# A change to a kernel

A Trainium2 kernel in Tile. Each change is traced through the code before it is run; then its result is given, and at the end why.

## The inputs

From the reference program:

~~~python
D_MODEL = 1024
BATCH = 1
SEQ = 256
DEPTH = 2
CHUNK = 64
Q_BLOCK = 128
ATTN_HEADS = 4
ATTN_WIDTH = D_MODEL // 2
ATTN_HEAD_DIM = ATTN_WIDTH // (2 * ATTN_HEADS)
POOL_WINDOWS = (2, 4, 8, 16)
POOL_GROUPS = len(POOL_WINDOWS)
POOL_WIDTH = D_MODEL // 4
POOL_GROUP_DIM = POOL_WIDTH // POOL_GROUPS
LRU_WIDTH = D_MODEL // 4
LRU_BLOCKS = 4
LRU_BLOCK_DIM = LRU_WIDTH // LRU_BLOCKS
LRU_C = 8.0
CONV_WIDTH = 4
MIX_WIDTH = ATTN_WIDTH + POOL_WIDTH + LRU_WIDTH
IN_WIDTH = 3 * ATTN_WIDTH + POOL_WIDTH + 2 * LRU_WIDTH
IN_SPLITS = (ATTN_WIDTH, 2 * ATTN_WIDTH, 3 * ATTN_WIDTH,
             3 * ATTN_WIDTH + POOL_WIDTH, 3 * ATTN_WIDTH + POOL_WIDTH + LRU_WIDTH)
D_FF = ((8 * D_MODEL // 3 + 127) // 128) * 128
N_EXPERTS = 8
TOP_K = 2
MOE_BLOCK = 256
LN_EPS = 1e-5
HEAD_NORM_EPS = 1e-5
kernel_name = 'hybrid_diffattn_pool_rglru_moe_deepnorm'
~~~

The reference program's inputs, by name, type and shape:

~~~text
x: float32 [1, 256, 1024]
w_in: float32 [2, 1024, 2304]
w_out: float32 [2, 1024, 1024]
attn_lambda: float32 [2, 4, 64]
attn_subln_g: float32 [2, 128]
pool_w: float32 [2, 4, 64, 64]
pool_scale: float32 [2, 256]
conv_w: float32 [2, 4, 256]
conv_b: float32 [2, 256]
lru_wa: float32 [2, 4, 64, 64]
lru_ba: float32 [2, 256]
lru_wi: float32 [2, 4, 64, 64]
lru_bi: float32 [2, 256]
lru_lambda: float32 [2, 256]
ln1_g: float32 [2, 1024]
ln1_b: float32 [2, 1024]
ln2_g: float32 [2, 1024]
ln2_b: float32 [2, 1024]
ffn_w_gate: float32 [1, 1024, 2816]
ffn_w_up: float32 [1, 1024, 2816]
ffn_w_down: float32 [1, 2816, 1024]
router_w: float32 [1, 1024, 8]
moe_w_gate: float32 [1, 8, 1024, 2816]
moe_w_up: float32 [1, 8, 1024, 2816]
moe_w_down: float32 [1, 8, 2816, 1024]
~~~

## The kernel

This version passes the check below. Parts that the changes do not touch are left out, as marked.

~~~python
import math
from contextlib import ExitStack, contextmanager
import concourse.bass as bass
from concourse import mybir
from concourse._compat import with_exitstack
from concourse.masks import make_identity
F32 = mybir.dt.float32
F32R = mybir.dt.float32r
I32 = mybir.dt.int32
AF = mybir.ActivationFunctionType
ALU = mybir.AluOpType
AX = mybir.AxisListType
PSUM = bass.MemoryType.PSUM
P = 128
T = 256
NT = T // P
D = 1024
KD = D // P
DEPTH = 2
HEADS = 4
HD = 64
ATT = 512
LRU_C = 8.0
DFF = 2816
NE = 8
LN_EPS = 1e-5
HEAD_EPS = 1e-5
ALPHA = (2.0 * DEPTH) ** 0.25
NEG = -1.0e30
# ... lines 30 to 43 stand in the diff
    return bass.AP(tensor=ap.tensor, offset=ap.offset + offset, ap=[[0, P], [1, n]])
@with_exitstack
def trunk(ctx, tc, x, w_in, w_out, col_params, row_params, block_params,
          ln1_g, ln1_b, ln2_g, ln2_b, ffn_w_gate, ffn_w_up, ffn_w_down,
          router_w, moe_w_gate, moe_w_up, moe_w_down, out):
    nc = tc.nc
    vec, act, gp, pe = nc.vector, nc.scalar, nc.gpsimd, nc.tensor
    tiny = ctx.enter_context(tc.tile_pool(name="tiny", bufs=1))
    edge = ctx.enter_context(tc.tile_pool(name="edge", bufs=1, side="right"))
    const = ctx.enter_context(tc.tile_pool(name="const", bufs=1))
    rawp = ctx.enter_context(tc.tile_pool(name="rawp", bufs=RAW_BUFS))
    splitp = ctx.enter_context(tc.tile_pool(name="splitp", bufs=SPLIT_BUFS))
    dense = ctx.enter_context(ExitStack())
    mid = dense.enter_context(tc.tile_pool(name="mid", bufs=1))
    midt = dense.enter_context(tc.tile_pool(name="midt", bufs=1))
    mixing = dense.enter_context(ExitStack())
    split2 = mixing.enter_context(tc.tile_pool(name="split2", bufs=SPLIT2_BUFS, side="right"))
    mid2 = mixing.enter_context(tc.tile_pool(name="mid2", bufs=1, side="right"))
    odd2 = mixing.enter_context(tc.tile_pool(name="odd2", bufs=1, side="right"))
    accp = dense.enter_context(tc.tile_pool(name="accp", bufs=4, space=PSUM))
    mmp = dense.enter_context(tc.tile_pool(name="mmp", bufs=3, space=PSUM))
    tpp = dense.enter_context(tc.tile_pool(name="tpp", bufs=1, space=PSUM))
    rings = [rawp] * RAW_BUFS
    splits = [splitp] * SPLIT_BUFS + [split2] * SPLIT2_BUFS
# ... lines 68 to 73 stand in the diff
            pool = rings[taken[0] % len(rings)]
            taken[0] += 1
        raw = pool.tile(shape, F32, tag="raw", name="raw")
        return raw
    def split_tiles(shape):
        pool = splits[parted[0] % len(splits)]
        parted[0] += 1
        hi = pool.tile(shape, F32R, tag="hi", name="hi")
        lo = pool.tile(shape, F32R, tag="lo", name="lo")
        return hi, lo
    def weight(src, halves=False):
# ... lines 85 to 91 stand in the diff
            hi, lo = split_tiles([P, na // 2, nb])
            act.copy(hi, raw[:, s, :])
            with after(hold.pop(0) if len(hold) > 1 else hold[0]):
                last_lo[:] = [vec.tensor_sub(lo, raw[:, s, :], hi.bitcast(F32))]
            parts += [(hi[:, i, :], lo[:, i, :]) for i in range(na // 2)]
        return parts
    def part(w, s):
        return w[0][:, s], w[1][:, s]
    def cols(w, c0, n):
        return w[:, c0:c0 + n].rearrange("(k p) n -> p k n", p=P)
    def rows(w, k0, n):
        return w[k0 * P:(k0 + n) * P, :].rearrange("(k p) n -> p k n", p=P)
    def split_to(hi, lo, src):
        return act.copy(hi, src), vec.tensor_sub(lo, src, hi.bitcast(F32))
    @contextmanager
    def after(*instructions):
        with ExitStack() as st:
            for i in instructions:
                if i is not None:
                    st.enter_context(tc.issue_after(i.ins))
            yield
    def mm3(ps, lhs, rhs, first, last):
        (lh, ll), (rh, rl) = lhs, rhs
        pe.matmul(ps, lh, rh, start=first, stop=False)
        pe.matmul(ps, ll, rh, start=False, stop=False)
        return pe.matmul(ps, lh, rl, start=False, stop=last)
    x_nat = const.tile([P, NT, D], F32, tag="x_nat", name="x_nat")
# ... lines 119 to 121 left out
    base = {nm: 16 + 4 * i for i, nm in enumerate(("conv_b", "ba", "bi", "lam", "psc"))}
# ... lines 123 to 137 left out
    def rsqrt(dst, src, scale, eps, n):
        gp.tensor_scalar(dst, src, float(scale), float(eps), op0=ALU.mult, op1=ALU.add)
        gp.tensor_tensor(dst, dst, expo[:, :n], op=ALU.pow)
    def layer_norm(ln, xs, dst, g_t, b_t):
        st = ln.tile([P, 2, 6], F32, tag="st", name="st", bufs=2)
        for n in range(2):
            vec.bn_stats(st[:, n, :], xs[:, n * 512:(n + 1) * 512])
# ... lines 145 to 148 left out
        for n in range(2):
            s = slice(n * 512, (n + 1) * 512)
            vec.scalar_tensor_tensor(dst[:, s], xs[:, s], mv[:, 0:1], g_t[:, s], op0=ALU.subtract, op1=ALU.mult)
            last = vec.scalar_tensor_tensor(dst[:, s], dst[:, s], rs, b_t[:, s], op0=ALU.mult, op1=ALU.add)
        return last
    def transposed_split(src, hi, lo, t, spare=False):
        for h in range(2):
            pool, tag = (accp, "acc") if spare else (mmp, "mm") if h else (tpp, "tp")
            tp = pool.tile([P, 4, P], F32, tag=tag, name="tp")
            for k in range(4):
                turned = pe.transpose(tp[:, k, :], src[:, (4 * h + k) * P:(4 * h + k + 1) * P], ident)
            s = (slice(None), slice(4 * h, 4 * h + 4), slice(t * P, (t + 1) * P))
            last = split_to(hi[s], lo[s], tp)
        return turned, last
    def gb(g, b, l, g_b=None):
        if g_b is None:
            g_b = raw_tile([P, 2, D])
        nc.sync.dma_start(g_b[:, 0, :], bcast_rows(g, l * D, D))
        nc.sync.dma_start(g_b[:, 1, :], bcast_rows(b, l * D, D))
        return g_b[:, 0, :], g_b[:, 1, :]
    def new_xT():
        return (const.tile([P, KD, T], F32R, tag="xh", name="xh"), const.tile([P, KD, T], F32R, tag="xl", name="xl"))
    def project(src, c0, w=None):
        w = w or weight(cols(src, c0, 256))
        ps = mmp.tile([P, 2, T], F32, tag="mm", name="mm")
        for c in range(2):
            s = slice(c * P, (c + 1) * P)
            for k in range(KD):
                mm3(ps[:, c, :], part(w[k], s), (xT[0][:, k, :], xT[1][:, k, :]), k == 0, k == KD - 1)
        return ps
    def project_rows(ps, w, t):
        tok = slice(t * P, (t + 1) * P)
# ... lines 181 to 188 left out
    def tmp(i, shape, name):
        tile = (odd2 if i in (0, 3, 4, 6, 7) else mid2).tile(shape, F32, tag="t%d" % i, name=name)
# ... lines 191 to 194 left out
    for g, w in enumerate((2, 4, 8, 16)):
        s = slice((g % 2) * 64, (g % 2) * 64 + 64)
# ... lines 197 to 202 left out
    def load_params():
        for j in range(2):
            s = slice(j * 64, (j + 1) * 64)
# ... lines 206 to 211 left out
    def params():
        tp = tpp.tile([P, 4, P], F32, tag="tp", name="tp")
        pe.transpose(tp[:, 0, 0:NPAR], par_rows, ident[0:NPAR, 0:NPAR])
        vec.tensor_copy(par, tp[:, 0, 0:NPAR])
# ... lines 216 to 218 left out
        act.activation(sp["t"], sp["a"], AF.Exp, scale=-1.0)
# ... lines 220 to 224 left out
        for n in (15, 13, 11, 9, 7, 5, 3):
            vec.scalar_tensor_tensor(sp["p"], sp["p"], 1.0 / n, sp["q"], op0=ALU.add, op1=ALU.mult)
        vec.scalar_tensor_tensor(sp["p"], sp["p"], 1.0, sp["s"], op0=ALU.add, op1=ALU.mult)
        vec.tensor_scalar(sp["t"], lamc, -1.0, 0.0, op0=ALU.mult, op1=ALU.max)
        vec.scalar_tensor_tensor(sp["p"], sp["p"], 2.0, sp["t"], op0=ALU.mult, op1=ALU.add)
        vec.tensor_scalar_mul(clam, sp["p"], -LRU_C)
    def row_forms():
# ... lines 232 to 234 left out
        vec.reduce_sum(lvs, lvp, axis=AX.X)
        lve = midt.tile([P, DEPTH, 2], F32, tag="ms1", name="lve")
        act.activation(lve, lvs, AF.Exp)
        for l in range(DEPTH):
            lam_init = 0.8 - 0.6 * math.exp(-0.3 * l)
            vec.scalar_tensor_tensor(negl[:, l:l + 1], lve[:, l, 1:2], -lam_init, lve[:, l, 0:1],
                                     op0=ALU.add, op1=ALU.subtract)
            vec.tensor_scalar_mul(gsub[:, l, :], gsub[:, l, :], 1.0 - lam_init)
    def acc_banks():
        return [[accp.tile([P, 512], F32, tag="acc", name="acc") for n in range(2)] for t in range(NT)]
    def rows_times(pa, t, lhs, w, first, last):
        tok = slice(t * P, (t + 1) * P)
        for n in range(2):
            s = slice(n * 512, (n + 1) * 512)
            for k in range(2):
                mm = mm3(pa[t][n], (lhs[0][:, k, tok], lhs[1][:, k, tok]), part(w[k], s), first and k == 0, last and k == 1)
        return mm
    def residual_norm(pa, g_t, b_t, t):
        xs = mid.tile([P, D], F32, tag="pr1%d" % t, name="xs")
        for n in range(2):
            s = slice(n * 512, (n + 1) * 512)
            vec.scalar_tensor_tensor(xs[:, s], x_nat[:, t, s], ALPHA, pa[t][n], op0=ALU.mult, op1=ALU.add)
        return layer_norm(midt, xs, x_nat[:, t, :], g_t, b_t)
    def mixer(l, mixT, then, upcoming):
        S = {}
# ... lines 260 to 263 left out
        def project_values():
            if l == 0:
                return project_first_values()
            w = list(begun)
            for t in range(NT):
# ... lines 269 to 273 left out
                act.copy(v[:, t, :], ps.rearrange("p a b -> p (a b)"))
        def project_first_values():
            nc.sync.dma_start(x_nat[:, 0, :], x[0:P, :])
            warm = tpp.tile([P, 4, P], F32, tag="tp", name="warm")
            for _ in range(WARM):
                pe.transpose(warm[:, 0, :], ident, ident)
            ps = [mmp.tile([P, 2, 256], F32, tag="mm", name="mm") for t in range(NT)]
            _, split = transposed_split(x_nat[:, 0, :], *xT, 0, True)
# ... lines 282 to 285 left out
            _, split = transposed_split(x_nat[:, 1, :], *xT, 1, True)
# ... lines 287 to 338 left out
        def recurrent_gelu():
            xg = S["xg"]
# ... lines 341 to 346 left out
            vec.scalar_tensor_tensor(gl, gl, 0.5, S["hs"], op0=ALU.mult, op1=ALU.mult)
# ... lines 348 to 355 left out
                    pt = accp.tile([P, hpb, ke], F32, tag="acc", name="sc")
# ... lines 357 to 361 left out
        def softmax(b):
# ... lines 363 to 368 left out
            for h0, m, pt in sc:
# ... lines 370 to 373 left out
                for j in range(hpb):
                    act.activation(pr[m][:, h0 + j, :], pt[:, j, :], AF.Exp, bias=nm[:, m, h0 + j:h0 + j + 1],
                                   scale=HD ** -0.5, accum_out=rs[:, m, h0 + j:h0 + j + 1])
# ... lines 377 to 412 left out
        def heads(b):
            pr, rs = S["pr", b]
            pT = mid2.tile([P, NT, HEADS, P], F32, tag="pT", name="pT")
            for kt in range(b + 1):
                tp = tpp.tile([P, HEADS, P], F32, tag="tp", name="tp")
# ... lines 418 to 444 left out
        def turn_heads(b):
            tok = slice(b * P, (b + 1) * P)
            tp = tpp.tile([P, HEADS, P], F32, tag="tp", name="tp")
# ... lines 448 to 505 left out
        g_t, b_t = gb(ln1_g, ln1_b, l, const.tile([P, 2, D], F32, tag="xl", name="g_b") if l == DEPTH - 1 else None)
        blocks = (0, 2, 4)
        ws = [S.pop(("wo", k0), None) or weight(rows(w_out[l], k0, 2)) for k0 in blocks]
# ... lines 509 to 511 left out
        for t in range(NT):
# ... lines 513 to 517 left out
            normed = residual_norm(pa, g_t, b_t, t)
        then(1, normed, None)
    def ffn_piece(i):
        return weight(cols((ffn_w_gate, ffn_w_up)[i % 2][0], 256 * (i // 2), 256))
    def dense_ffn(then):
        NCH = DFF // 256
        hTs = {}
        def hT_tile(j):
            ht = mid2.tile([P, 2, 2, T], F32R, tag=("qT", "kT", "v", "pT")[j % 4], name="hT")
            hTs[j] = (ht[:, 0, :, :], ht[:, 1, :, :])
            return hTs[j]
        def up_part(j):
            pg = project(ffn_w_gate[0], 256 * j)
            sg = tmp(j % 2, [P, 2, T], "sg")
            act.activation(sg, pg, AF.Silu)
            pu = project(ffn_w_up[0], 256 * j)
            vec.tensor_mul(sg, pu, sg)
            split_to(*hT_tile(j), sg)
        def rows_part():
            ws = list(begun)
            for t in range(NT):
                for j in range(2):
                    ps = mmp.tile([P, 2, 256], F32, tag="mm", name="mm")
                    for i in (2 * j, 2 * j + 1):
                        if len(ws) == i:
                            ws.append(ffn_piece(i))
                        mm = project_rows(ps[:, i % 2, :], ws[i], t)
# ... lines 545 to 547 left out
        def rows_h(t, j, ps):
            hT = hT_tile(j) if t == 0 else hTs[j]
            sg = tmp(2 + 2 * j + t, [P, 2, P], "sg")
            act.activation(sg, ps[:, 0, :].rearrange("p (a b) -> p a b", a=2), AF.Silu)
            vec.tensor_mul(sg, ps[:, 1, :].rearrange("p (a b) -> p a b", a=2), sg)
            tp = tpp.tile([P, 2, P], F32, tag="tp", name="tp")
            for k in range(2):
                pe.transpose(tp[:, k, :], sg[:, k, :], ident)
            tok = slice(t * P, (t + 1) * P)
            split_to(hT[0][:, :, tok], hT[1][:, :, tok], tp)
        rows_part()
        pa = acc_banks()
        for j in range(2, NCH):
            up_part(j)
            if j < NCH - 1:
                w = weight(rows(ffn_w_down[0], 2 * (j - 2), 2))
                for t in range(NT):
                    rows_times(pa, t, hTs[j - 2], w, j == 2, False)
        g_t, b_t = gb(ln2_g, ln2_b, 0)
        js = range(NCH - 3, NCH)
        ws = [weight(rows(ffn_w_down[0], 2 * j, 2)) for j in js]
        begun[:] = [weight(cols(w_in[1], 2 * ATT + 256 * i, 256)) for i in range(2)]
        begun_lo = last_lo[0]
        mm = None
        for t in range(NT):
            for j, w in zip(js, ws):
                if t > 0 and j == js[-1]:
                    mm = then(0, normed, begun_lo) or mm
                with after(mm if t > 0 else None):
                    mm = rows_times(pa, t, hTs[j], w, False, j == NCH - 1)
            normed = residual_norm(pa, g_t, b_t, t)
# ... lines 579 to 586 left out
    def turn_next(t, normed, begun_lo):
        if t == 0:
            xT_next[:] = new_xT()
            with after(begun_lo):
                turned, split = transposed_split(x_nat[:, 0, :], *xT_next, 0)
            marks[:] = [split[1]]
            return turned
        hold[:] = [marks[0], normed]
    def turn_last(mm):
        with after(mm):
            return transposed_split(x_nat[:, 1, :], *xT, 1, True)[1][1]
# ... lines 598 to 602 left out
    R = lambda nm, shape, dt=F32: tiny.tile(shape, dt, tag="r_" + nm, name="r_" + nm)
# ... lines 604 to 606 left out
    before = mid.tile([P, P], F32, tag="before", name="before")
    gp.memset(before, 1.0)
    gp.affine_select(before, before, pattern=[[1, P]], compare_op=ALU.is_gt, fill=0.0, base=0, channel_multiplier=-1)
    ones = mid.tile([P, P], F32, tag="ones", name="ones")
    gp.memset(ones, 1.0)
    slots = const.tile([P, P], F32, tag="slots", name="slots")
    gp.iota(slots, pattern=[[1, P]], base=1, channel_multiplier=0, allow_small_or_imprecise_dtypes=True)
# ... lines 614 to 619 left out
    def logits(t):
        xr_ = mid.tile([P, KD, P], F32, tag="pr10", name="xr_")
        for h in range(2):
            tp = tpp.tile([P, 4, P], F32, tag="tp", name="tp") if h else mmp.tile([P, 4, P], F32, tag="mm", name="tp")
            for k in range(4):
                mm = pe.transpose(tp[:, k, :], x_nat[:, t, (4 * h + k) * P:(4 * h + k + 1) * P], ident)
            copied = act.copy(xr_[:, 4 * h:4 * h + 4, :], tp)
# ... lines 627 to 630 left out
        act.copy(lg[:, t, :], pl)
# ... lines 632 to 634 left out
    def stay_warm(n, mm):
        with after(mm):
            ps = accp.tile([P, 2, T], F32, tag="acc", name="warm")
            for _ in range(n):
                pe.matmul(ps, mixT[0][:, 0, 0:P], mixT[0][:, 0:2, :], start=True, stop=True)
    def choose(t):
# ... lines 641 to 645 left out
        vec.tensor_tensor(c1, lj, le, op=ALU.is_gt)
        vec.tensor_tensor(c2, lj, le, op=ALU.is_equal)
        vec.tensor_mul(c2, c2, ltri)
        vec.tensor_add(c1, c1, c2)
        vec.reduce_sum(rank, c1, axis=AX.X)
# ... lines 651 to 655 left out
        return vec.scalar_tensor_tensor(place[:, t, :], p_, 1.0, sel[:, t, :], op0=ALU.add, op1=ALU.mult)
    def route(t, normed, _):
        if t == 0:
            xn.extend(const.tile([P, NT, D], F32R, tag=nm, name="xn") for nm in ("xh", "xl"))
            marks[:] = [normed]
        with after(logits(t)):
            act.copy(xn[0][:, t, :], x_nat[:, t, :])
        with after(normed):
            if t > 0:
                choose(0)
            vec.tensor_sub(xn[1][:, t, :], x_nat[:, t, :], xn[0][:, t, :].bitcast(F32))
        if t > 0:
# ... lines 668 to 672 left out
            with after(placed):
                vec.tensor_copy(tokens, pc)
    def widen():
        mixing.close()
        splits[:] = [splitp] * SPLIT_BUFS
        more.append(ctx.enter_context(tc.tile_pool(name="more", bufs=MORE_BUFS, side="right")))
        rings[:] = [rawp] * RAW_BUFS + more * MORE_BUFS
        taken[0] = 0
    more = []
# ... lines 682 to 684 left out
    psA = moe.enter_context(tc.tile_pool(name="psA", bufs=4, space=PSUM))
    psB = moe.enter_context(tc.tile_pool(name="psB", bufs=2, space=PSUM))
    psC = moe.enter_context(tc.tile_pool(name="psC", bufs=1, space=PSUM))
    psD = moe.enter_context(tc.tile_pool(name="psD", bufs=1, space=PSUM))
    mo = moe.enter_context(tc.tile_pool(name="mo", bufs=1))
    acc = x_nat
    mot = moe.enter_context(tc.tile_pool(name="mot", bufs=1))
    M = lambda nm, shape, dt=F32, tag=None: (mo if tag else mot).tile(shape, dt, tag=tag or "m_" + nm, name="m_" + nm)
    halves = M("halves", [P, 2, HALF])
    gp.iota(halves, pattern=[[0, 2], [1, HALF]], base=1, channel_multiplier=0, allow_small_or_imprecise_dtypes=True)
    lower = M("lower", [P, NE, NE])
    gp.memset(lower, 1.0)
    gp.affine_select(lower, lower, pattern=[[1, NE], [-1, NE]], compare_op=ALU.is_gt, fill=0.0, base=0, channel_multiplier=0)
    numbers = M("numbers", [P, NE])
    gp.iota(numbers, pattern=[[1, NE]], base=0, channel_multiplier=0, allow_small_or_imprecise_dtypes=True)
    ranks = M("ranks", [P, NE])
    for i, r in enumerate(RANKS):
        gp.memset(ranks[:, i:i + 1], float(r))
    chosen = M("chosen", [P, NE], I32)
    def places(place_cols, small):
        O = const.tile([P, NT, 2, P], F32R, tag="O", name="O")
        for t in range(NT):
            for j, of_half in enumerate(small):
# ... lines 708 to 729 stand in the diff
                        pe.matmul(ps[:, j, 0:n, :], xn[i][:, t, (k + j) * P:(k + j + 1) * P], O[:, t, :, :],
                                  start=(t == 0), stop=(t == NT - 1))
                if xg is not None:
                    (vec.tensor_copy if i and not wide else act.copy)(xg[i][:, k:k + 2, :], ps[:, :, n - 1, :])
                if xs is not None:
                    part_ = ps[:, :, 0, 0:HALF]
                    act.copy(xs[:, k:k + 2, :], part_) if i == 0 else vec.tensor_add(xs[:, k:k + 2, :], xs[:, k:k + 2, :], part_)
        return xg, xs
    groups = {}
    routed = []
    def begin_group(g):
        first, small = GROUPS[g][0], [SMALL[i] for i in GROUPS[g]]
        cols_ = (routed[0] if g else place)[:, :, first:first + len(small)]
        O, last = places(cols_, small)
        if g == 0:
            hold[-1] = last
        xg, xs = gather(O, small, g == 0)
        groups[g] = [xg, O, xs]
    begin_group(0)
    with after(hold[-1]):
        gate = M("gate", [P, NT, NE])
        nmx = M("nmx", [P, NT])
        vec.tensor_reduce(nmx, lg, axis=AX.X, op=ALU.max, negate=True)
# ... lines 753 to 756 left out
        vec.reduce_sum(den, gate, axis=AX.X)
# ... lines 758 to 761 left out
    def order_experts():
        key = M("key", [P, NE])
        vec.tensor_copy(key, tokens)
        vec.memset(key[:, 0:1], float(2 * T))
        le = key[:, :, None].to_broadcast([P, NE, NE])
        lj = key[:, None, :].to_broadcast([P, NE, NE])
        c1 = M("c1", [P, NE, NE], tag="yh")
        c2 = M("c2", [P, NE, NE], tag="yl")
        rank = M("rank", [P, NE])
        vec.tensor_tensor(c1, lj, le, op=ALU.is_gt)
        vec.tensor_tensor(c2, lj, le, op=ALU.is_equal)
        vec.tensor_mul(c2, c2, lower)
        vec.tensor_add(c1, c1, c2)
        vec.reduce_sum(rank, c1, axis=AX.X)
        vec.tensor_tensor(c1, rank[:, None, :].to_broadcast([P, NE, NE]), ranks[:, :, None].to_broadcast([P, NE, NE]),
                          op=ALU.is_equal)
        at = M("at", [P, NE])
        vec.tensor_mul(c2, c1, numbers[:, None, :].to_broadcast([P, NE, NE]))
        vec.reduce_sum(at, c2, axis=AX.X)
        vec.tensor_copy(chosen, at)
        for src, name in ((place, "place_s"), (gate, "gate_s")):
            to = M(name, [P, NT, NE])
            for t in range(NT):
                vec.tensor_mul(c2, c1, src[:, t, None, :].to_broadcast([P, NE, NE]))
                vec.reduce_sum(to[:, t, :], c2, axis=AX.X)
            routed.append(to)
        vec.tensor_scalar(small64, rank, float(FIRST_SMALL), float(P - HALF), op0=ALU.is_ge, op1=ALU.mult)
        vec.memset(small64[:, 0:1], float(P - HALF))
        vec.tensor_add(at, tokens, small64)
        vec.tensor_copy(ends, at)
        vec.tensor_reduce(key[:, 0:1], at, axis=AX.X, op=ALU.max)
        vec.tensor_copy(count, key[:, 0:1])
    chunks = [(f, min(FC, DFF - f)) for f in range(0, DFF, FC)]
# ... lines 795 to 800 stand in the diff
        kn = 2048 // n
        for k0 in range(0, KD, kn):
# ... lines 803 to 808 stand in the diff
                    for k in ks:
                        for i in range(2):
# ... lines 811 to 816 stand in the diff
        pu = psA.tile([P, FC], F32, tag="gu", name="pu")
        for k0 in range(0, KD, 2):
# ... lines 819 to 829 stand in the diff
        nk = n // P
        tp = psC.tile([P, 4, P], F32, tag="tp", name="tp_h")
        for k in range(nk):
            pe.transpose(tp[:, k, :], hh[:, k * P:(k + 1) * P], ident)
# ... lines 834 to 860 stand in the diff
        nk = n // P
        for k0 in range(0, nk, 2):
            w = weight(rows(ws[2], f // P + k0, 2))
            for k in range(2):
                first, last = f + k0 + k == 0, f + (k0 + k + 1) * P == DFF
                halves = [(py[nn], slice(nn * 512, (nn + 1) * 512)) for nn in range(2)]
                for i in range(2):
                    for ps, s in halves:
# ... lines 869 to 916 stand in the diff
            vec.tensor_scalar(nmean[:, t:t + 1], sums[:, t, 0:1], sums[:, t, 1:2], -1.0 / D, op0=ALU.add, op1=ALU.mult)
            act.activation(dev, acc[:, t, :], AF.Square, bias=nmean[:, t:t + 1], accum_out=ssq[:, t:t + 1])
# ... lines 919 to 992 stand in the diff
            rings[:] = [rawp] * RAW_BUFS
            hold[:] = [None]
            vec.tensor_add(place, place, small64[:, None, :].to_broadcast([P, NT, NE]))
            for r in range(2):
                vec.tensor_scalar_add(slots, slots, float(P))
                with tc.For_i(0, NE, 1) as e:
# ... lines 999 to 1008 stand in the diff
        rsqrt(rs[:, t:t + 1], ssq[:, t:t + 1], 1.0 / D, LN_EPS, 1)
        for n in range(2):
            s = slice(n * 512, (n + 1) * 512)
            vec.scalar_tensor_tensor(normed[:, t, s], acc[:, t, s], nmean[:, t:t + 1], g_t[:, s], op0=ALU.add, op1=ALU.mult)
        for n in range(2):
            s = slice(n * 512, (n + 1) * 512)
            vec.scalar_tensor_tensor(normed[:, t, s], normed[:, t, s], rs[:, t:t + 1], b_t[:, s], op0=ALU.mult, op1=ALU.add)
        for n in range(1 + t):
            w = D // (1 + t)
            (nc.sync, nc.scalar)[n].dma_start(out[t * P:(t + 1) * P, n * w:(n + 1) * w], normed[:, t, n * w:(n + 1) * w])
_INS = ['x', 'w_in', 'w_out', 'col_params', 'row_params', 'block_params', 'ln1_g', 'ln1_b', 'ln2_g', 'ln2_b',
        'ffn_w_gate', 'ffn_w_up', 'ffn_w_down', 'router_w', 'moe_w_gate', 'moe_w_up', 'moe_w_down']
def kernel(**inputs):
# ... lines 1022 to 1032 left out
    for name in _INS:
        a = _np.ascontiguousarray(inputs[name])
        arrays[f"in_{name}_dram"] = a
        h = nc.dram_tensor(f"in_{name}_dram", a.shape, mybir.dt.from_np(a.dtype), kind="ExternalInput").ap()
        args.append(h.rearrange("b s d -> (b s) d") if name == 'x' else h)
    o = nc.dram_tensor("out_0_dram", (1, T, D), F32, kind="ExternalOutput").ap()
    args.append(o.rearrange("b s d -> (b s) d"))
# ... lines 1040 to 1043 left out
~~~

## The check

Each version is built for the chip and then run in the instruction-level simulator with its race detector on. The run must end, and the outputs must be finite and agree with the reference within bounds. A version can fail by a data race, a semaphore race, a deadlock, NaN or inf, wrong values, a read of memory that it has not written, or a refusal by the build. The simulator fills memory that was never written with NaN and refuses most reads of bytes that still belong to an earlier tile. Tile gives a tile its slot at its first write; tiles of one tag take their slots in the order in which the code first writes them, while other ready work may be reordered; a deadlock over slots is found when the kernel is built.

## Change 1, to the kernel above

~~~diff
--- before.py
+++ after.py
@@ -30,14 +30,15 @@
 FC = 512
 RAW_BUFS = 5
 MORE_BUFS = 8
+EARLY = 6
 SPLIT_BUFS = 6
 SPLIT2_BUFS = 2
 WARM = 12
 FILL = (6, 4, 5)
-RANKS = (0, 1, 5, 2, 6, 3, 7, 4)
+RANKS = (0, 1, 5, 2, 3, 6, 4, 7)
 FIRST_SMALL = 5
 SMALL = tuple(r == 0 or r >= FIRST_SMALL for r in RANKS)
-GROUPS = ((0,), (1,), (2, 3), (4, 5), (6, 7))
+GROUPS = ((0,), (1,), (2, 3), (4,), (5, 6), (7,))
 HALF = 64
 TINY, EDGE = 160, 480
 def bcast_rows(ap, offset, n):
@@ -68,6 +69,7 @@
     parted = [0]
     taken = [0]
     hold = [None]
+    issued = [None]
     last_lo = [None]
     def raw_tile(shape, pool=None):
         if pool is None:
@@ -85,7 +87,7 @@
         _, na, nb = src.shape
         raw = raw_tile([P, na, nb])
         for s in (slice(0, na // 2), slice(na // 2, na)) if halves else (slice(0, na),):
-            nc.sync.dma_start(raw[:, s, :], src[:, s, :])
+            issued[:] = [nc.sync.dma_start(raw[:, s, :], src[:, s, :])]
         parts = []
         for a0 in range(0, na, na // 2):
             s = slice(a0, a0 + na // 2)
@@ -708,22 +710,22 @@
                 last = vec.tensor_scalar(O[:, t, j, :], halves.rearrange("p a b -> p (a b)") if of_half else slots,
                                          place_cols[:, t, j:j + 1], None, op0=ALU.is_equal)
         return O[:, :, 0:len(small), :], last
-    def turn_places(O):
+    def turn_places(O, tag="OT"):
         n = O.shape[2]
-        OT = mo.tile([P, 2, NT, P], F32R, tag="OT", name="OT")
+        OT = mo.tile([P, 2, NT, P], F32R, tag=tag, name="OT")
         tp = psC.tile([P, 2, NT, P], F32, tag="tp", name="tp")
         for j in range(n):
             for t in range(NT):
                 pe.transpose(tp[:, j, t, :], O[:, t, j, :].bitcast(F32), ident)
         act.copy(OT[:, 0:n, :, :], tp[:, 0:n, :, :])
         return OT
-    def gather(O, small, wide=False):
+    def gather(O, small, wide=False, home=None):
         n = len(small)
         xg = None if small[-1] else [mo.tile([P, KD, P], F32R, tag=tag, name="xg") for tag in ("xgh", "xgl")]
         xs = mo.tile([P, KD, HALF], F32, tag="xs", name="xs") if small[0] else None
         for k in range(0, KD, 2):
             for i in range(2):
-                pool, tag = (psA, "gu") if wide else ((psD, "sg"), (psC, "tp"))[i]
+                pool, tag = home or (psA, "gu") if wide else ((psD, "sg"), (psC, "tp"))[i]
                 ps = pool.tile([P, 2, 2, P], F32, tag=tag, name="ps_g")
                 for j in range(2):
                     for t in range(NT):
@@ -795,6 +797,19 @@
     wide = [(f, min(FC, (DFF - f) // 2)) for f in range(0, DFF, 2 * FC)]
     def expert_weights(e):
         return [w[0][bass.ds(e, 1), :, :].rearrange("e a b -> (e a) b") for w in (moe_w_gate, moe_w_up, moe_w_down)]
+    unsplit = [0]
+    def piece(src):
+        _, _, n = src.shape
+        unsplit[0] += 1
+        if len(rings) < unsplit[0] <= len(rings) + EARLY:
+            raw = [splitp.tile([P, n], F32, tag=tag, name="raw_s") for tag in ("hi", "lo")]
+            for k in range(2):
+                issued[:] = [nc.sync.dma_start(raw[k], src[:, k, :])]
+            return raw
+        raw = raw_tile([P, 2, n])
+        issued[:] = [nc.sync.dma_start(raw, src)]
+        return [raw[:, k, :] for k in range(2)]
+    later = []
     def up_part(ws, xg, f, n, between=None):
         pg = psA.tile([P, FC], F32, tag="gu", name="pg")
         pu = psA.tile([P, FC], F32, tag="gu", name="pu")
@@ -803,6 +818,8 @@
             if k0 + kn == KD and between is not None:
                 between()
             for ps, w_ in ((pg, ws[0]), (pu, ws[1])):
+                if later and (k0 > 0 or ps is pu):
+                    later.pop(0)()
                 w = weight(cols(w_[k0 * P:(k0 + kn) * P, :], f, n))
                 for h in range(0, kn, kn // 2):
                     ks = range(h, h + kn // 2)
@@ -811,6 +828,8 @@
                             pe.matmul(ps[:, :n], xg[i][:, k0 + k, :], w[k][0], start=(k0 + k + i == 0), stop=False)
                     for k in ks:
                         pe.matmul(ps[:, :n], xg[0][:, k0 + k, :], w[k][1], start=False, stop=(k0 + k == KD - 1))
+        while later:
+            later.pop(0)()
         return pg, pu
     def small_up_part(ws, xs, f, n, between=None):
         pg = psA.tile([P, FC], F32, tag="gu", name="pg")
@@ -819,11 +838,12 @@
             if k0 + 2 == KD and between is not None:
                 between()
             for ps, w_ in ((pg, ws[0]), (pu, ws[1])):
-                raw = raw_tile([P, 2, 2 * n])
-                nc.sync.dma_start(raw, cols(w_[k0 * P:(k0 + 2) * P, :], f, 2 * n))
+                if later and (k0 > 0 or ps is pu):
+                    later.pop(0)()
+                raw = piece(cols(w_[k0 * P:(k0 + 2) * P, :], f, 2 * n))
                 for k in range(2):
                     for h in range(2):
-                        pe.matmul(ps[h * HALF:(h + 1) * HALF, :n], xs[:, k0 + k, :], raw[:, k, h * n:(h + 1) * n],
+                        pe.matmul(ps[h * HALF:(h + 1) * HALF, :n], xs[:, k0 + k, :], raw[k][:, h * n:(h + 1) * n],
                                   start=(k0 + k == 0), stop=(k0 + k == KD - 1))
         return pg, pu
     def small_turn(n, hh):
@@ -834,27 +854,26 @@
         hs = mo.tile([P, 4, 2, HALF], F32, tag="hs", name="hs")
         act.copy(hs[:, :nk, :, :], tp[:, :nk, :].rearrange("p k (h c) -> p k h c", h=2))
         return hs
-    def small_down_part(ws, py, f, n, hs):
+    def down_pieces(ws, f, n):
+        return (piece(rows(ws[2], f // P + k0, 2)) for k0 in range(0, 2 * n // P, 2))
+    def small_down_part(pieces, py, f, n, hs):
         nk = n // P
-        for k0 in range(0, 2 * nk, 2):
-            raw = raw_tile([P, 2, D])
-            nc.sync.dma_start(raw, rows(ws[2], f // P + k0, 2))
+        for k0, raw in zip(range(0, 2 * nk, 2), pieces):
             for k in range(k0, k0 + 2):
                 for nn in range(2):
-                    pe.matmul(py[nn * HALF:(nn + 1) * HALF, :], hs[:, k % nk, k // nk, :], raw[:, k - k0, nn * 512:(nn + 1) * 512],
+                    pe.matmul(py[nn * HALF:(nn + 1) * HALF, :], hs[:, k % nk, k // nk, :], raw[k - k0][:, nn * 512:(nn + 1) * 512],
                               start=(f + k == 0), stop=(f + (k + 1) * P == DFF))
     def glu(pg, pu, n):
         sg = mo.tile([P, FC], F32, tag="sg", name="sg")
         act.activation(sg[:, :n], pg[:, :n], AF.Silu)
         vec.tensor_mul(sg[:, :n], pu[:, :n], sg[:, :n])
         return sg
-    def turn(f, n, hh, last=False):
+    def turn(f, n, hh):
         nk = n // P
         tp = psC.tile([P, 4, P], F32, tag="tp", name="tp_h")
         for k in range(nk):
             pe.transpose(tp[:, k, :], hh[:, k * P:(k + 1) * P], ident)
-        tags = ("xgh", "xgl") if last else ("hTh", "hTl")
-        hT = [mo.tile([P, 2, 2, P], F32R, tag=tag, name="hT").rearrange("p a b c -> p (a b) c") for tag in tags]
+        hT = [mo.tile([P, 4, P], F32R, tag=tag, name="hT") for tag in ("hTh", "hTl")]
         split_to(hT[0][:, :nk, :], hT[1][:, :nk, :], tp[:, :nk, :])
         return hT
     def down_part(ws, py, f, n, hT):
@@ -869,48 +888,34 @@
                         pe.matmul(ps, hT[i][:, k0 + k, :], w[k][0][:, s], start=(first and i == 0), stop=False)
                 for ps, s in halves:
                     pe.matmul(ps, hT[0][:, k0 + k, :], w[k][1][:, s], start=False, stop=last)
-    def last_down_part(ws, py, f, hT):
-        raw = raw_tile([P, 2, D])
-        for nn in range(2):
-            s = slice(nn * 512, (nn + 1) * 512)
-            nc.sync.dma_start(raw[:, :, s], rows(ws[2], f // P, 2)[:, :, s])
-        for nn in range(2):
-            s = slice(nn * 512, (nn + 1) * 512)
-            hi, lo = split_tiles([P, 2, 512])
-            split_to(hi, lo, raw[:, :, s])
-            for k in range(2):
-                mm3(py[nn], (hT[0][:, k, :], hT[1][:, k, :]), (hi[:, k, :], lo[:, k, :]), False, k == 1)
     def y_banks():
         return [psB.tile([P, 512], F32, tag="y", name="py") for n in range(2)]
-    def combine(onehot, gate_cols, py, sums=None):
-        for n in range(2):
+    def combine(onehot, gate_cols, py, home=None):
+        def half(n, t):
+            if t == 0:
+                y = [mo.tile([P, 512], F32R, tag=tag, name="y") for tag in ("yh", "yl")]
+                split_to(*y, py[n])
+                parts[n] = y
             s = slice(n * 512, (n + 1) * 512)
-            if sums is not None and n == 1:
-                yf = mo.tile([P, 512], F32, tag="yh", name="yf")
-                act.copy(yf, py[n])
-                parts = [(onehot.bitcast(F32), yf)]
-            else:
-                yh = mo.tile([P, 512], F32R, tag="yh", name="yh")
-                yl = mo.tile([P, 512], F32R, tag="yl", name="yl")
-                split_to(yh, yl, py[n])
-                parts = [(onehot, yh), (onehot, yl)]
-            for t in range(NT):
-                ps = (psD if sums is None else psA).tile([P, 512], F32, tag="sg" if sums is None else "gu", name="ps_c")
-                for i, (o, y) in enumerate(parts):
-                    pe.matmul(ps, o[:, t, :], y, start=(i == 0), stop=(i == len(parts) - 1))
-                vec.scalar_tensor_tensor(acc[:, t, s], ps, gate_cols[:, t, :], acc[:, t, s], op0=ALU.mult, op1=ALU.add,
-                                         accum_out=None if sums is None else sums[:, t, n:n + 1])
-    def small_combine(onehot, gate_cols, py):
+            pool, tag = home or (psD, "sg")
+            ps = pool.tile([P, 512], F32, tag=tag, name="ps_c")
+            for i, y in enumerate(parts[n]):
+                pe.matmul(ps, onehot[:, t, :], y, start=(i == 0), stop=(i == 1))
+            vec.scalar_tensor_tensor(acc[:, t, s], ps, gate_cols[:, t, :], acc[:, t, s], op0=ALU.mult, op1=ALU.add)
+        parts = {}
+        return [lambda n=n, t=t: half(n, t) for n in range(2) for t in range(NT)]
+    def small_combine(onehot, gate_cols, py, sums=None):
         yh = mo.tile([P, 512], F32R, tag="yh", name="yh")
         yl = mo.tile([P, 512], F32R, tag="yl", name="yl")
         split_to(yh, yl, py)
-        for n in range(2):
+        def half(n, t):
             r, s = slice(n * HALF, (n + 1) * HALF), slice(n * 512, (n + 1) * 512)
-            for t in range(NT):
-                ps = psD.tile([P, 512], F32, tag="sg", name="ps_c")
-                for i, y in enumerate((yh, yl)):
-                    pe.matmul(ps, onehot[r, t, :], y[r, :], start=(i == 0), stop=(i == 1))
-                vec.scalar_tensor_tensor(acc[:, t, s], ps, gate_cols[:, t, :], acc[:, t, s], op0=ALU.mult, op1=ALU.add)
+            ps = (psA if sums is not None else psD).tile([P, 512], F32, tag="sg" if sums is None else "gu", name="ps_c")
+            for i, y in enumerate((yh, yl)):
+                pe.matmul(ps, onehot[r, t, :], y[r, :], start=(i == 0), stop=(i == 1))
+            vec.scalar_tensor_tensor(acc[:, t, s], ps, gate_cols[:, t, :], acc[:, t, s], op0=ALU.mult, op1=ALU.add,
+                                     accum_out=None if sums is None else sums[:, t, n:n + 1])
+        return [lambda n=n, t=t: half(n, t) for t in range(NT) for n in range(2)]
     def squares(sums):
         dev = mo.tile([P, D], F32, tag="xgh", name="dev")
         for t in range(NT):
@@ -919,74 +924,20 @@
     sums = mot.tile([P, NT, 2], F32, tag="sums", name="sums")
     nmean = mot.tile([P, NT], F32, tag="nmean", name="nmean")
     ssq = mot.tile([P, NT], F32, tag="ssq", name="ssq")
-    group_of = {i: g for g, members in enumerate(GROUPS) for i in members}
-    numbered = {0: 0}
-    def weights_at(i):
-        if i not in numbered:
-            numbered[i] = nc.values_load(chosen[0:1, i:i + 1], engines=[mybir.EngineType.SP], min_val=0, max_val=NE - 1)
-        return expert_weights(numbered[i])
-    def turn_h(i, f, n, hh, last):
-        return small_turn(n, hh) if SMALL[i] else turn(f, n, hh, last)
-    steps = [(i, f, n) for i in range(NE) for f, n in (wide if SMALL[i] else chunks)]
-    prev = None
-    turned = []
-    for step in steps + [None]:
-        now = prev
-        between = lambda: turned.append(turn_h(*now, step is None))
-        if step is not None:
-            i, f, n = step
-            members = GROUPS[group_of[i]]
-            xg, _, xs = groups[group_of[i]]
-            if SMALL[i]:
-                pgu = small_up_part(weights_at(i), xs, f, n, between if now else None)
-            else:
-                pgu = up_part(weights_at(i), xg, f, n, between if now else None)
-            if i == members[-1] and step == [s for s in steps if s[0] == i][-1] and i + 1 < NE:
-                begin_group(group_of[i] + 1)
-        else:
-            between()
-        if now is not None:
-            i1, f1, n1, _ = now
-            g1 = group_of[i1]
-            if f1 == 0:
-                py = y_banks()[:1] if SMALL[i1] else y_banks()
-                if i1 == GROUPS[g1][0]:
-                    groups[g1][1] = turn_places(groups[g1][1])
-            if step is None:
-                last_down_part(weights_at(i1), py, f1, turned.pop())
-                g_t, b_t = gb(ln2_g, ln2_b, 1, raw_tile([P, 2, D], more[0]))
-            elif SMALL[i1]:
-                small_down_part(weights_at(i1), py[0], f1, n1, turned.pop())
-            else:
-                down_part(weights_at(i1), py, f1, n1, turned.pop())
-            if step is None or step[0] != i1:
-                onehot = groups[g1][1][:, i1 - GROUPS[g1][0], :, :]
-                gate_cols = routed[1][:, :, i1:i1 + 1]
-                if SMALL[i1]:
-                    small_combine(onehot, gate_cols, py[0])
-                else:
-                    combine(onehot, gate_cols, py, None if step else sums)
-                if step is None:
-                    squares(sums)
-        if step is not None:
-            prev = (i, f, n, glu(*pgu, n))
-        if step == steps[0]:
-            order_experts()
-            for t in range(NT):
-                act.activation(acc[:, t, :], x_nat[:, t, :], AF.Copy, scale=ALPHA)
     def more_places(e):
         pg_e = mot.tile([P, 2, NT, 2], F32, tag="pg_e", name="pg_e")
         for j in range(2):
             vec.tensor_copy(pg_e[:, 0, :, j:j + 1], place[:, :, bass.ds(e, 1)])
             vec.tensor_copy(pg_e[:, 1, :, j:j + 1], gate[:, :, bass.ds(e, 1)])
         O, _ = places(pg_e[:, 0, :, :], (False,))
-        OT = turn_places(O)
-        xg, _ = gather(O, (False,))
+        OT = turn_places(O, "xs")
+        xg, _ = gather(O, (False,), home=(psA, "gu"))
         ws = expert_weights(e)
         py = y_banks()
         for f, n in chunks:
             down_part(ws, py, f, n, turn(f, n, glu(*up_part(ws, xg, f, n), n)))
-        combine(OT[:, 0, :, :], pg_e[:, 1, :, 0:1], py)
+        for part_ in combine(OT[:, 0, :, :], pg_e[:, 1, :, 0:1], py, (psA, "gu")):
+            part_()
     def overflow():
         most = nc.values_load(count[0:1, 0:1], min_val=0, max_val=T + P - HALF)
         with tc.If(most > P):
@@ -999,10 +950,67 @@
                     end = nc.values_load(ends[0:1, bass.ds(e, 1)], min_val=0, max_val=T + P - HALF)
                     with tc.If(end > (r + 1) * P):
                         more_places(e)
+    group_of = {i: g for g, members in enumerate(GROUPS) for i in members}
+    numbered = {0: 0}
+    def weights_at(i):
+        if i not in numbered:
+            with after(*issued):
+                numbered[i] = nc.values_load(chosen[0:1, i:i + 1], engines=[mybir.EngineType.SP], min_val=0, max_val=NE - 1)
+        return expert_weights(numbered[i])
+    def turn_h(i, f, n, hh):
+        return small_turn(n, hh) if SMALL[i] else turn(f, n, hh)
+    steps = [(i, f, n) for i in range(NE) for f, n in (wide if SMALL[i] else chunks)]
+    prev = None
+    turned = []
+    for step in steps + [None]:
+        now = prev
+        between = lambda: turned.append(turn_h(*now))
+        if step is not None:
+            i, f, n = step
+            members = GROUPS[group_of[i]]
+            xg, _, xs = groups[group_of[i]]
+            if SMALL[i]:
+                pgu = small_up_part(weights_at(i), xs, f, n, between if now else None)
+            else:
+                pgu = up_part(weights_at(i), xg, f, n, between if now else None)
+            if i == members[-1] and step == [s for s in steps if s[0] == i][-1] and i + 1 < NE:
+                begin_group(group_of[i] + 1)
+        else:
+            rings[:] = more * MORE_BUFS
+            pieces = list(down_pieces(weights_at(now[0]), *now[1:3]))
+            between()
+            overflow()
+        if now is not None:
+            i1, f1, n1, _ = now
+            g1 = group_of[i1]
+            if f1 == 0:
+                if i1 == NE - 1:
+                    py = [psD.tile([P, 512], F32, tag="sg", name="py")]
+                else:
+                    py = y_banks()[:1] if SMALL[i1] else y_banks()
+                if i1 == GROUPS[g1][0]:
+                    groups[g1][1] = turn_places(groups[g1][1])
+            if SMALL[i1]:
+                small_down_part(pieces if step is None else down_pieces(weights_at(i1), f1, n1), py[0], f1, n1, turned.pop())
+            else:
+                down_part(weights_at(i1), py, f1, n1, turned.pop())
+            if step is None:
+                g_t, b_t = gb(ln2_g, ln2_b, 1, raw_tile([P, 2, D], more[0]))
+            if step is None or step[0] != i1:
+                onehot = groups[g1][1][:, i1 - GROUPS[g1][0], :, :]
+                gate_cols = routed[1][:, :, i1:i1 + 1]
+                later[:] = small_combine(onehot, gate_cols, py[0], None if step else sums) if SMALL[i1] else combine(onehot, gate_cols, py)
+                if step is None:
+                    for part_ in later:
+                        part_()
+                    later.clear()
+                    squares(sums)
+        if step is not None:
+            prev = (i, f, n, glu(*pgu, n))
+        if step == steps[0]:
+            order_experts()
             for t in range(NT):
-                vec.reduce_sum(sums[:, t, :], acc[:, t, :].rearrange("p (a b) -> p a b", a=2), axis=AX.X)
-            squares(sums)
-    overflow()
+                act.activation(acc[:, t, :], x_nat[:, t, :], AF.Copy, scale=ALPHA)
     normed = const.tile([P, NT, D], F32, tag="xh", name="normed")
     rs = mot.tile([P, NT], F32, tag="rs", name="rs")
     for t in range(NT):
~~~

### Trace

1. Hunks in order.
 - Constants: `EARLY = 6`; new `RANKS`; `GROUPS` becomes six groups, the last `(7,)`.
 - `issued` holds the last SP weight DMA; `weight` sets it.
 - `turn_places` gets a tag; `gather` gets `home`, and its pool line changes.
 - `piece` puts some weights in `splitp` tags `hi`/`lo`; `later` holds deferred combine parts.
 - `up_part`, `small_up_part` pop `later`; `small_down_part` takes pieces.
 - `turn` loses `last`; `last_down_part` goes; `combine`, `small_combine` return lambdas.
 - `more_places` uses tag `xs` for its OT, and passes `home=(psA, "gu")`.
 - The step loop moves after `overflow`'s definition, and `overflow()` is called inside the last trip. Expert 7's `py` is a `psD` tile with tag `sg`.

2. Which positions are small? `SMALL` is `r == 0 or r >= 5`, so the eight positions are small, large, small, large, large, small, large, small. Groups (0,), (1,), (2,3), (4,), (5,6), (7,) give flags (T,), (F,), (T,F), (F,), (T,F), (T,). `gather` makes `xg` when the last flag is false and `xs` when the first is true, which fits each group. `wide` is f=0, n=512; f=1024, n=512; f=2048, n=384. For the last, 2n = 768 and 2048+768 = 2816 = DFF. Indices close.

3. Does `piece` fit its slots? With `rings` of 5+8 = 13, pieces 14 to 19 go to `splitp`, at most [P, 1024] F32, 4096 B. A `hi` slot holds half of a 2048-element raw, 1024 words, 4096 B. Six pieces, each one `hi` and one `lo`, meet six buffers. Both halves are written by DMAs before the matmuls read `raw[k]`. The other branch returns views of `raw`, written whole. Closed.

4. Can `later` strand a part? A combine has 2 x 2 = 4 parts. `small_up_part` has k0 = 0, 2, 4, 6 with two operands, so 8 visits and 7 possible pops. `up_part` at n=512 has kn=4, 4 visits and 3 pops, then `while later:` drains the rest. The next group's `turn_places`, which reuses tag `OT`, comes after that up part, so deferred reads of the old one precede it in the code. In `combine`, half n=0 at t=0 and t=1 precede the new `yh`/`yl` at n=1. Closed.

5. Does `with after(*issued)` order anything in a circle? The edge runs from the `values_load` to an SP DMA already traced, backward in code order. `chosen` comes from `order_experts`, traced after the first step. `None` is skipped by `if i is not None`. Closed.

6. The last trips with PSUM. The pools are psA four `gu`, psB two `y`, psC one `tp`, psD one `sg`: eight banks.
 - Trip step=(7,0,512), now=expert 6's last chunk: the up part runs, then expert 6's down part, and `later` gets expert 6's four combine parts, which use `home or (psD, "sg")`, thus psD.
 - Trip step=(7,1024,512), now=(7,0,512): `small_up_part` pops all four parts, then f1 == 0 runs `py = [psD.tile([P, 512], F32, tag="sg", name="py")]`. `small_down_part` writes it with `start=(f + k == 0)`. The only psD slot now belongs to `py`.
 - Trip step=(7,2048,384), now=(7,1024,512): more accumulation into `py`.
 - Trip step=None, now=(7,2048,384): three pieces are loaded into `more`, `between()` makes `hs`, and `overflow()` is traced. Only after it come `small_down_part` with `stop=(f + (k + 1) * P == DFF)` and `small_combine`, whose `split_to(yh, yl, py)` reads `py`.
 So `py` is live across the whole of `overflow()`.

7. Does anything in `overflow()` take psD? `more_places` goes through five users. `turn_places(O, "xs")` takes psC. `up_part` takes psA, `y_banks` psB, `turn` psC. `combine(..., (psA, "gu"))` resolves `home or (psD, "sg")` to psA. The remaining one is `gather(O, (False,), home=(psA, "gu"))`.

8. Its pool line is `pool, tag = home or (psA, "gu") if wide else ((psD, "sg"), (psC, "tp"))[i]`. A Python conditional binds looser than `or`, so it reads `(home or (psA, "gu")) if wide else ((psD, "sg"), (psC, "tp"))[i]`. The call leaves `wide` at False, so `home` is never looked at. At k=0, i=0 the result is (psD, "sg"); at i=1 it is (psC, "tp"). This happens for all four k values.

9. So `ps_g` wants the one psD slot while `py` holds it. Could `py` be released first? Its remaining accessors are the last `small_down_part` matmuls and `split_to`, both traced after the `If`/`For_i` blocks. Instructions outside an `If` cannot be interleaved with those inside, so these accessors cannot run before `ps_g`'s first write in the middle of the block. `ps_g` waits on the release of `py`, the release waits on matmuls after the block, and the block cannot finish without `ps_g`.

10. Does the data decide it? `overflow` guards at run time with `tc.If(most > P)`, but its body is traced and given slots in every build, whatever the routing. Could `py` take its slot later than `ps_g`? Its first write is at f=0, two trips earlier, and tiles of one tag are first written in code order. The cycle stands on every schedule.

11. Remaining places, briefly. The preloaded pieces lie in `more`, while `overflow` switches `rings` to `rawp` alone, so they survive. OT under tag `xs` is 2x2x128x4 = 2048 B against 8x64x4 = 2048 B. Expert 7's one-hot stays under `OT`, untouched by the block. `sums` is written by `accum_out` for n=0,1 and t=0,1 before `squares` reads it. `gb` sets `g_t` after `overflow`, before the final normalisation.

12. Weighing. The operands, shapes and first writes examined close. One fault is certain on every schedule: the precedence in `gather` sends the overflow's `ps_g` to the psD slot that `py` keeps until after the block. The forecast is a deadlock over slots, found when the kernel is built, before any value or race can be seen.

Verdict before the run: it deadlocks (chance of passing: 4 in 100).

### Result

The version deadlocked.

~~~text
DeadlockException: Deadlock detected!
Tile ps_g_9157 (needed by I-9112, BassTileConditionalBlock from kernel.py::943) is waiting for a slot of tag 'sg' of pool 'psD' (bufs=1); all of that tag's slots are held by py_8969.
If the tiles on a line above must be live at the same time, raise bufs= for their tag or give some of them another tag.
  line 1048, in kernel: with _tile.TileContext(nc, schedule_with_timeline_sim=True) as tc:
~~~

## Trying a fix

Steps 6 to 9 found this fault: `ps_g_9157`, needed by the conditional block I-9112, is the overflow gather's tile at i = 0, and `py_8969` holds psD's only `sg` slot. One repair is to let `home` win whatever `wide` says; parentheses do that.

~~~diff
--- before.py
+++ after.py
@@ -726,5 +726,5 @@
         for k in range(0, KD, 2):
             for i in range(2):
-                pool, tag = home or (psA, "gu") if wide else ((psD, "sg"), (psC, "tp"))[i]
+                pool, tag = home or ((psA, "gu") if wide else ((psD, "sg"), (psC, "tp"))[i])
                 ps = pool.tile([P, 2, 2, P], F32, tag=tag, name="ps_g")
                 for j in range(2):
~~~

The overflow gather now takes only psA's four `gu` slots, whose last `pg` and `pu` were read by `glu` before the block; other gathers pass no `home` and choose as before. No pool grows. The block's `y`, `tp`, `xs`, `xgh` and `xgl` users meet tiles whose last uses precede it. What remains is a race or wrong value that the build's refusal hid, perhaps in the deferred parts; that seems unlikely. Chance of passing: 86 in 100.

The patched version passed the check.

The run confirms that honouring `home` removes the deadlock and that nothing else in the version stops the check; it does not show a chip's behaviour, since the patched version was not run on one. The patch cures the fault: the overflow gather really moves to psA, as its call asked. It adds no explicit edge between instructions, though the gather now waits for slots of psA, and it gives up no part of the change. The printed code shows no second line with this slip.

## Why change 1 failed

The deciding rule is that when all slots of a tag are held, one must be released before the tag's next tile can take it. The deadlock message shows it for psD's one `sg` slot. The precedence is a rule of Python, the line it acts on is in `gather`, and the block's atomicity comes from the scheduling of conditional blocks.

Before the change, `overflow()` stood after the loop and expert 7's output lay in `y_banks()`, so every psD tile of the loop could be released before the block asked for one.

On a chip. The build stops while the instructions are being ordered, so no program exists and nothing reaches a chip.

The trace in hindsight. The forecast was right. Step 8 decided it, by reading the precedence of the conditional; steps 6 and 9 supplied the live `py` and the block that cannot be split. Step 7 has one false count: "goes through five users" while it lists `turn_places`, `up_part`, `y_banks`, `turn` and `combine` and then adds `gather`, which makes six PSUM takers. The step's outcome is unaffected. Step 9's conclusion holds, but the ban on interleaving alone would still let the readers of `py` run ahead of the whole block. The code closes that way: `split_to(yh, yl, py)` writes tiles of the one-buffer tags `yh` and `yl` of `mo`, and `combine` inside the block writes earlier tiles of those tags. The first run bears out step 10: the build stops on the block whatever the routing.

The trace named no second fault, and none showed. The patched version keeps the lines behind the closures on `splitp`, `later` and `issued`, and those of step 11 on the preloaded pieces and on the OT under tag `xs`. Its pass agrees with them, though no run tested any of them alone, and the messages do not show whether the routing entered the overflow block at run time.

To carry over. When a block that is scheduled as a unit is moved before the last use of a tile, list the pool and tag that every tile inside the block really takes and check that a slot can be free for it, evaluating expressions such as `a or b if c else d` with the actual arguments.
